# A change to a kernel

A Trainium2 kernel in raw Bass. Each change is traced through the code before it is run; then its result is given, and at the end why.

## The inputs

From the reference program:

~~~python
D_MODEL = 1024
BATCH = 1
SEQ = 256
DEPTH = 2
GRID_W = 64
CTX_LEN = 256
N_MIXERS = 2
RET_HEADS = 4
RET_QK_DIM = D_MODEL // RET_HEADS
RET_V_DIM = 2 * D_MODEL // RET_HEADS
RET_CHUNK = 128
NAT_HEAD_DIM = 32
NAT_HEADS = D_MODEL // NAT_HEAD_DIM
NAT_WIN_ROWS = 8
NAT_WIN_COLS = 16
MLP_HIDDEN = 4 * D_MODEL
ROPE_BASE = 10000.0
LN_EPS = 1e-5
DN_ALPHA = (2.0 * DEPTH) ** 0.25
DN_BETA = (8.0 * DEPTH) ** -0.25
N_RET_LAYERS = (DEPTH + 1) // 2
N_NAT_LAYERS = DEPTH // 2
PLE_DIM = 256
D_FF = 2752
M_HEADS = 4
M_HEAD_DIM = 256
M_WIDTH = M_HEADS * M_HEAD_DIM
M_CHUNK = 64
CONV_K = 4
A_Q_HEADS = 16
A_KV_HEADS = 4
A_HEAD_DIM = 64
A_GROUP = A_Q_HEADS // A_KV_HEADS
A_WIDTH = A_Q_HEADS * A_HEAD_DIM
A_KV_WIDTH = A_KV_HEADS * A_HEAD_DIM
WINDOW = 128
A_BLOCK = 128
EPS = 1e-6
N_IN = 4 * M_WIDTH + 2 * M_HEADS + A_WIDTH + 2 * A_KV_WIDTH + 2 * D_MODEL
_drawn_inputs = setup_inputs
def setup_inputs(seed=0):
    out = dict(first_inputs(seed))
    for name, value in second_inputs(seed + 1).items():
        if name != "x":
            out[name + "_2"] = value
    return out
def setup_inputs(seed=0):
    import zlib
    import numpy as np
    out = dict(_drawn_inputs(seed))
    spreads = {}
    factors = {'ada_b': 3.061,
     'nat_rpb': 8.0,
     'ffn1_norm_2': 3.969,
     'mix_norm_2': 3.4,
     'm_conv_b_2': 52.312,
     'm_igate_b_2': 200.0,
     'm_out_norm_2': 5.407,
     'a_q_norm_2': 8.0,
     'a_k_norm_2': 8.0,
     'a_sinks_2': 39.318,
     'ffn2_norm_2': 4.056,
     'ple_norm_2': 36.355}
    for name, (base, spread) in spreads.items():
        noise = np.random.default_rng([zlib.crc32(name.encode()), seed]).standard_normal(out[name].shape)
        drawn = base * np.exp(spread * noise) if base else spread * noise
        out[name] = jnp.asarray(drawn.astype(out[name].dtype))
    for name, factor in factors.items():
        out[name] = (out[name] * factor).astype(out[name].dtype)
    return out
~~~

## The kernel

This version passes the check below. Parts that the changes do not touch are left out, as marked.

~~~python
from contextlib import ExitStack
import numpy as np
import concourse.bass as bass
from concourse import mybir
F32 = mybir.dt.float32
F32R = mybir.dt.float32r
ALU = mybir.AluOpType
ACT = mybir.ActivationFunctionType
AX = mybir.AxisListType.X
P = 128
D = 1024
KT = D // P
T = 256
TT = T // P
BANK = 512
DEPTH = 2
# ... lines 17 to 35 left out
FF_LAST = 192
MH = 4
MHD = 256
AH = 16
AKV = 4
AHD = 64
CONV_K = 4
BIG = -1e30
RING = 3
N_LAYER_DMAS = 14
BLOCK = 2048
O_QK, O_V, O_O, O_I, O_AQ, O_AK, O_GM, O_GA = 0, 2048, 3072, 4096, 4104, 5128, 5640, 6664
C_ID, C_ROPE, C_WIN, C_PAIR, C_HEAD, C_ABS, C_REL, C_MF, C_MB, C_TRI = 0, 128, 264, 328, 330, 334, 718, 1102, 1486, 1870
# ... lines 49 to 77 left out
    def __init__(self, sem, name, unit=1):
        self.sem, self.name, self.unit = sem, name, unit
        self.sent = self.taken = 0
    def up(self):
        self.sent += self.unit
        return self.unit
# ... lines 84 to 88 left out
    def next(self, n=1):
        self.taken += n * self.unit
        return self.at(self.taken)
def build(nc, a, out):
    now = {"layer": 0}
    with ExitStack() as ctx:
# ... lines 95 to 100 left out
        psum = ctx.enter_context(nc.psum_tensor("psum", [P, 8, BANK], F32))
# ... lines 102 to 104 left out
        X = sb("X", [P, 4, D])
        with nc.sbuf_tensor("xh", [P, KT, 2 * T], F32R) as xh, nc.sbuf_tensor("xl", [P, KT, 2 * T], F32R) as xl:
            pass
        n_probT, x_rest = sb("n_probT", [P, N_BUFS, 2, 2 * T]), sb("x_rest", [P, KT, 2 * T])
        with nc.sbuf_tensor("yh", [P, 4096], F32R) as yh, nc.sbuf_tensor("yl", [P, 4096], F32R) as yl:
# ... lines 110 to 112 left out
        with nc.sbuf_tensor("W_fp32r", [P, 13200], F32R) as W_fp32r:
# ... lines 114 to 123 left out
        U = X[:, 2:4, :]
        psum_full = signal("psum_full")
# ... lines 126 to 128 left out
        dve_out = signal("dve_out")
        act_part = signal("act_part")
        dve_part = signal("dve_part")
        act_own = signal("act_own")
        dve_own = signal("dve_own")
# ... lines 134 to 185 left out
        bank = {"last": [None] * 8}
# ... lines 187 to 210 left out
        def filled(key):
            return psum_full.at(unit(key)["full"])
        def bank_of(key):
            return psum[:, unit(key)["bank"], :]
# ... lines 215 to 219 left out
        def take_block(pe, source, parts=(), shape=None):
# ... lines 221 to 225 left out
            view = lambda t: t[:, s % RING, :block["size"]].rearrange("p (a b) -> p a b", a=block["shape"][1])
# ... lines 227 to 239 left out
        def release(s, ins=None, key=None):
# ... lines 241 to 247 left out
        def view(lo, a_, b_):
            return W[:, lo:lo + a_ * b_].rearrange("p (a b) -> p a b", a=a_)
# ... lines 250 to 252 left out
        def ln_col(layer, j, k, kt=slice(0, KT)):
            c0 = KT * (2 * DEPTH * k + 2 * layer + j)
# ... lines 255 to 265 left out
        rv_hi, rs_hi = (W_fp32r[:, c0:c0 + n * m].rearrange("p (a b) -> p a b", a=n) for c0, n, m in ((6400, 4, RET_V), (10496, 6, T)))
        rv_lo = yh[:, 0:2048].rearrange("p (a b) -> p a b", a=4)
        rs_lo = yh[:, 2048:2048 + 6 * T].rearrange("p (a b) -> p a b", a=6)
        rq_hi, rk_hi, rq_lo, rk_lo = (yl[:, c0:c0 + 4 * T].rearrange("p (a b) -> p a b", a=2) for c0 in range(0, 16 * T, 4 * T))
        r_exp, r_swap = view(10496, 4, 384), view(12032, 2, T)
        mod_rows = [W[:, 12544:12544 + BANK], W[:, 10240:10240 + BANK]]
        def ada_sum(layer, part):
            if layer == 0:
                return view(4352, 2, D)
            return view(0, 2, D) if part < 2 else view(0, 1, D) if part < 4 else view(6400, 1, D)
        nq, nk, nv = view(0, KT, T), view(2048, KT, 2 * T), view(6144, 4, D)
        n_bias = [view(10752, 4, 384), X[:, 2:4, :].rearrange("p a n -> p (a n)")[:, 0:1536].rearrange("p (h n) -> p h n", h=4)] + \
            [x_rest[:, 0:6, :].rearrange("p a n -> p (a n)")[:, 1536 * k:1536 * (k + 1)].rearrange("p (h n) -> p h n", h=4) for k in range(2)]
        n_inv, n_out = W[:, 12288:12544], W[:, 12544:12800]
        tri = W[:, 0:384]
        l_rows, sink, gbias = W[:, 12976:13104], W[:, 13104:13120], W[:, 13120:13128]
        l_p = view(640, TT, 256)
        rowv = [W[0:MH, 1152 + 256 * n:1408 + 256 * n] for n in range(8)]
        qk_post, qk_pre = view(3200, 16, T), view(7296, 16, T + 3)
# ... lines 285 to 292 stand in the diff
        sig_m = n_prob_a.rearrange("p a b c -> p (a b c)").rearrange("p (t n) -> p t n", t=TT)
        qn, kn, kT, av = view(7296, TT, D), view(9344, TT, 512), view(1152, AKV, T), view(2176, TT, 256)
        qT = view(10368, KT, T)
        squares = [W[:, 12416:12928], W[:, 2688:3200]]
        a_probT = view(7296, 2 * A_BUFS, 512)
        a_spread, a_inv = U[:, 0, 0:BANK], [U[:, 0, BANK:2 * BANK], U[:, 1, 0:BANK]]
        a_mask, ident_r = xh[:, 6, T:2 * T], xh[:, 7, T:T + P]
        ones = small[:, 331:332]
        pTh, pTl, ple = xh[:, 6:8, T:2 * T], xl[:, 6:8, T:2 * T], view(5248, TT, D)
        f_tok = [view(1152 + 2 * BANK * k, TT, BANK) for k in range(2)]
# ... lines 303 to 318 left out
        def x_op(t):
            return lambda kt, tt: t[:, kt, tt * P:(tt + 1) * P]
# ... lines 321 to 332 left out
        def m_cols(h, k):
            return small[:, 96 + 16 * (h % 2) + 2 * k:98 + 16 * (h % 2) + 2 * k]
# ... lines 335 to 357 left out
        def _(pe):
# ... lines 359 to 372 left out
            def tokens_by_features(name, kts, col0, ncols, tts, oh, ol, owner, mkblock, split_k=None, after=None, ready=None, mid=None,
                                   each=None, chunks=None, order=None, late=None, parts=None):
                split_k = split_k or [(k, min(4, kts - k)) for k in range(0, kts, 4)]
                outs = {}
                for b, (c, i) in enumerate(order or [(c, i) for c in range(ncols // BANK) for i in range(len(split_k))]):
                    k0, kn_ = split_k[i]
                    stacked = parts and k0 + kn_ == kts
                    wh, wl, n = take_block(pe, mkblock(k0, kn_, col0 + (chunks[c] if chunks else c) * BANK, BANK),
                                           parts(c) if stacked else ())
                    for tt in tts:
                        if k0 == 0:
                            outs[c, tt] = open_unit(pe, (name, c, tt), owner)
                        for k in range(kn_):
                            kt = k0 + k
                            if ready and c == 0 and tt == tts[0]:
                                pe.wait_ge(out_of(ready(kt)), emptied(ready(kt)))
                            if late and kt == c == 0 and tt == tts[-1]:
                                pe.wait_ge(out_of(late), emptied(late))
                            if stacked and kt == kts - 1:
                                mm(outs[c, tt], oh(kt, tt), wh[:, k, :], False, False)
                                ins = mm(outs[c, tt], ol(kt, tt), wh[:, k, :], False, True)
                            else:
                                ins = mm3(outs[c, tt], oh(kt, tt), ol(kt, tt), wh[:, k, :], wl[:, k, :],
                                          kt == 0, kt == kts - 1)
                        if kt == kts - 1:
                            close_unit((name, c, tt), ins)
                        if mid and b == 0 and tt == tts[0]:
                            mid()
                        if each and tt != tts[-1]:
                            each(2 * b)
                    if kt < kts - 1:
                        release(n, ins)
                    else:
                        release(n, key=(name, c, tts[-1]))
                    if each:
                        each(2 * b + 1)
                    if after:
                        after(b)
# ... lines 411 to 494 left out
            def mlp(layer, tts, ready):
                n_tok = len(tts) * P
                for c in range(MLP_CHUNKS):
# ... lines 498 to 507 left out
                    features_by_tokens(("up", layer), c * D, KT, n_tok, "dve",
                                       lambda *k: wblock(a["mlp_w1"][layer], *k), base=c * KT,
                                       after=lambda b: (b in in_up and ask_modulation(1, c, in_up[b]), b in more_up and ask_modulation(1, 4, more_up[b]),
                                                        layer == 0 and last and b == 3 and modulation_rows(1, 4)),
                                       ready=ready if c == 0 else None)
                    tokens_by_features(("down", layer, c), KT, 0, D, tts, hid(yh, n_tok), hid(yl, n_tok), "dve",
                                       lambda k0, kn_, c0, cn: wblock(a["mlp_w2"][layer], c * KT + k0, kn_, c0, cn),
                                       after=lambda b: (b in in_down and ask_modulation(1, c, in_down[b]), last and in_last_down(b),
# ... lines 516 to 536 left out
            wb = lambda *k: wblock(a["ret_w_in"][0], *k)
# ... lines 538 to 542 left out
            for h in range(RET_HEADS):
# ... lines 544 to 549 left out
                tokens_by_features(("rv", h), KT, 2 * D + h * RET_V, RET_V, range(4), x_op(xh), x_op(xl), "dve", wb,
                                   after=lambda b: h == 0 and modulation(0, 2, 2 + b))
# ... lines 552 to 597 left out
            wb = lambda *k: wblock(a["nat_w_in"][0], *k)
# ... lines 599 to 670 left out
            def turn_x(name, us, source=None, after=None):
                if after:
                    pe.wait_ge(out_of(after), emptied(after))
# ... lines 674 to 767 left out
            def hybrid_layer(i):
# ... lines 769 to 773 left out
                wb = lambda *k: lblock(w, *k)
# ... lines 775 to 779 left out
                tokens_by_features("mq", KT, O_QK, 2 * D, range(2), x_op(xh), x_op(xl), "act", wb, ready=pairs_of("mx"),
                                   mid=lambda: turn_x("mx", (2, 3), after=(("fd", 1), 1, 1)),
                                   after=lambda b: b > 1 and b % 2 == 0 and turn_qk(b // 2 - 1), chunks=(0, 2, 1, 3))
# ... lines 783 to 789 left out
                def turn_gates(b):
# ... lines 791 to 794 left out
                    for tt in range(TT):
                        ins = mm(o[:, tt * 8:tt * 8 + 8], mif_rows[:, tt * P:(tt + 1) * P], ident[0:2 * MH, 0:2 * MH], True, True)
                    close_unit(("mifs",), ins)
                tokens_by_features("mv", KT, O_V, D, range(2), x_op(xh), x_op(xl), "dve", wb, after=turn_gates)
                pe.wait_ge(out_of(("mifs",)), emptied(("mifs",)))
                g8 = small[:, 64:80].rearrange("p (t g) -> p t g", t=TT)
                transposes(("mifT",), "dve", [g8[:, tt, c:c + MH] for c in (0, MH) for tt in range(TT)])
                tokens_by_features("mo", KT, O_O, D, range(2), x_op(xh), x_op(xl), "act", wb)
                pe.wait_ge(x_ready.sem, x_ready.next())
                pe.wait_ge(row_ready.sem, row_ready.next())
                o = open_unit(pe, ("mcol",), "dve")
                for n in range(4):
# ... lines 807 to 817 stand in the diff
                        for d in range(2):
                            ins = mm(o[:, lo:lo + T - t0], qk_post[:, 8 + 2 * h + d, s * P:(s + 1) * P],
                                     qk_post[:, 2 * h + d, t0:T], d == 0, d == 1)
                    close_unit(("ms", h), ins)
                def mvalues(h):
                    pe.wait_ge(out_of(("ms", h)), emptied(("ms", h)))
                    if h == 0:
                        pe.wait_ge(out_of(("mv", 1, 1)), emptied(("mv", 1, 1)))
# ... lines 826 to 844 stand in the diff
                def turn_qk_heads(b):
                    if b == 1:
                        pe.wait_ge(out_of(("aq", 1, 1)), emptied(("aq", 1, 1)))
                        for u in range(4):
                            transposes(("qT", u), "act", [qn[:, tt, kt * P:(kt + 1) * P] for kt in (2 * u, 2 * u + 1) for tt in range(TT)])
                    if b == 2:
                        pe.wait_ge(out_of(("ak", 0, 1)), emptied(("ak", 0, 1)))
                        for u in range(2):
                            transposes(("kT", u), "act", [kn[:, tt, j * P:(j + 1) * P] for j in (2 * u, 2 * u + 1) for tt in range(TT)])
                tokens_by_features("bm", KT, 0, D, range(2), hid(yh, T), hid(yl, T), "dve",
                                   lambda *k: lblock(a["w_branch_m_2"], *k), ready=ready, after=turn_qk_heads)
                pe.wait_ge(out_of(("kT", 1)), emptied(("kT", 1)))
                def ascores(n):
                    qt, c0, nh = a_heads(n)
                    h0, w_ = c0 - 16 * qt, P * (qt + 1)
# ... lines 860 to 879 left out
                def avalues(n):
# ... lines 881 to 885 left out
                    for i in range(2):
                        kv, s, lo = (2 * g + i, 0, i * T) if qt == 0 else (g, i, g % 2 * T)
# ... lines 888 to 926 left out
                tokens_by_features("wo", KT, 0, D, range(2), x_op(xh), x_op(xl), "dve",
                                   lambda *k: lblock(a["w_out_2"], *k), ready=pairs_of("mg"),
                                   mid=lambda: turn_x("mg", (2, 3), merged, ("ba", 1, 1)),
                                   after=lambda b: b == 2 and turn_x("f2", (0, 1), after=("wo", 0, 1)))
# ... lines 931 to 941 left out
                feed_forward(2, pairs_of("f2"), mid=lambda: turn_x("f2", (2, 3), after=("wo", 1, 1)),
                             after=lambda: turn_x("pl", (0, 1), after=(("fd", 2), 0, 1)))
# ... lines 944 to 950 left out
        def _(act):
            def act_(o, i, f=ACT.Copy, **k):
                return nc.scalar.activation(o, i, f, **k)
            def operand(key, dst, affine=()):
# ... lines 955 to 962 left out
                act_(dst, o if len(dst.shape) == 2 else o.rearrange("p (a b) -> p a b", a=dst.shape[1])).then_inc(act_part.sem, act_part.up())
# ... lines 964 to 1009 left out
                    act.wait_ge(psum_full.sem, filled((("up", layer), t)))
# ... lines 1011 to 1096 left out
            def nat_exp(n):
# ... lines 1098 to 1100 left out
                for j in range(2):
                    c = 8 * (n // 4) + 4 * (n // 2 % 2) + 2 * (n % 2) + j
                    act_(prob(n, j), psum[:, 2 * (n % 2) + j, :], ACT.Exp, scale=-1.0, bias=small[:, 192 + 2 * n + j:193 + 2 * n + j],
                         accum_out=small[:, 256 + c:257 + c]).then_inc(exp_done.sem, exp_done.up())
# ... lines 1105 to 1143 left out
            def gained(name, col, us):
                for u in us:
# ... lines 1146 to 1149 left out
                    ins.then_inc(act_part.sem, act_part.up())
            def operand_rms(name, col, final, between=None):
# ... lines 1152 to 1156 left out
                squares_of(1, final).then_inc(act_part.sem, act_part.up())
            def hidden_part(n, m):
# ... lines 1159 to 1163 left out
                ins.then_inc(act_part.sem, act_part.up())
            def feed_forward(n, at):
                for c in range(FF_CHUNKS):
                    for tt in range(TT):
                        if c == FF_CHUNKS - 1:
                            act.wait_ge(psum_full.sem, filled(("fu", n, c, tt)))
                            act_(f_tok[c % 2][:, tt, 0:FF_LAST], bank_of(("fu", n, c, tt))[:, 0:FF_LAST], ACT.Silu,
                                 scale=rms[tt]).then_inc(last_gated.sem, last_gated.up())
# ... lines 1172 to 1176 left out
                        act_(f_tok[c % 2][:, tt, :], o, ACT.Silu, scale=rms[tt]).then_inc(act_out.sem, act_out.up())
# ... lines 1178 to 1181 left out
            def hybrid_layer(i):
# ... lines 1183 to 1192 left out
                ins.then_inc(act_part.sem, act_part.up())
# ... lines 1194 to 1196 left out
                def qk_tokens(c):
                    for tt in range(TT):
                        act.wait_ge(psum_full.sem, filled(("mq", c, tt)))
                        act_(f_tok[c % 2][:, tt, :], bank_of(("mq", c, tt)), scale=rms[tt]).then_inc(act_out.sem, act_out.up())
# ... lines 1201 to 1209 left out
                def qk_silu(g):
                    act.wait_ge(dve_part.sem, dve_part.next())
                    x = qk_post[:, qk_tile(g):qk_tile(g) + 2, :]
                    act_(x, x, ACT.Silu).then_inc(conv_done.sem, conv_done.up())
                def values(c):
                    for tt in range(TT):
                        act.wait_ge(psum_full.sem, filled(("mv", c, tt)))
                        o = bank_of(("mv", c, tt)).rearrange("p (h n) -> p h n", h=2)
                        act_(v_hi[:, tt, 2 * c:2 * c + 2, 0:MHD], o, scale=rms[tt]).then_inc(value_high.sem, value_high.up())
# ... lines 1219 to 1229 left out
                act_(mif_rows, bank_of(("mif",))[0:2 * MH, 0:T]).then_inc(act_out.sem, act_out.up())
# ... lines 1231 to 1236 left out
                act.wait_ge(dve_part.sem, dve_part.next())
                act_(rowv[2], rowv[2], ACT.Exp).then_inc(act_own.sem, act_own.up())
                act.wait_ge(act_own.sem, act_own.now())
                act_(rowv[2], rowv[2], ACT.Ln, bias=1.0).then_inc(act_part.sem, act_part.up())
                act.wait_ge(dve_part.sem, dve_part.next())
                act_(rowv[7], rowv[5], ACT.Exp, scale=-1.0).then_inc(row_ready.sem, row_ready.up())
                for c in range(2):
                    for tt in range(TT):
                        act.wait_ge(psum_full.sem, filled(("mo", c, tt)))
                        dst = sig_o0[:, tt, :] if c == 0 else x_rest[:, 2 * tt:2 * tt + 2, T:2 * T]
                        o = bank_of(("mo", c, tt))
# ... lines 1248 to 1272 stand in the diff
                            act.wait_ge(psum_full.sem, filled(("hmT", u)))
                            o = bank_of(("hmT", u))
                            for j in range(2):
                                ins = act_(yh[:, (2 * u + j) * T:(2 * u + j + 1) * T], o[:, j * T:(j + 1) * T],
                                           scale=vt[:, V_MO + 2 * u + j:V_MO + 2 * u + j + 1])
                            ins.then_inc(act_part.sem, act_part.up())
                    for tt in range(TT):
                        act.wait_ge(psum_full.sem, filled((*name, tt)))
                        o = bank_of((*name, tt))
                        n = 512 if name[0] == "aq" else 256
                        if name[0] == "ak":
                            act_(av[:, tt, :], o[:, 256:512], scale=rms[tt])
                        if name != ("aq", 0):
                            act.wait_ge(squares_used.sem, squares_used.next())
                        act_(squares[tt][:, 0:n], o[:, 0:n], ACT.Square, scale=rms[tt]).then_inc(act_part.sem, act_part.up())
                act.wait_ge(squares_used.sem, squares_used.next(2))
                for u in range(4):
                    act.wait_ge(psum_full.sem, filled(("qT", u)))
                    o = bank_of(("qT", u)).rearrange("p (j t) -> p j t", j=2)
                    act_(qT[:, 2 * u:2 * u + 2, :], o, scale=vt[:, V_AQ:V_AQ + 1]).then_inc(act_out.sem, act_out.up())
                for u in range(2):
                    act.wait_ge(psum_full.sem, filled(("kT", u)))
                    o = bank_of(("kT", u)).rearrange("p (j t) -> p j t", j=2)
                    act_(kT[:, 2 * u:2 * u + 2, :], o, scale=vt[:, V_AK:V_AK + 1]).then_inc(act_out.sem, act_out.up())
                def softmax(n):
                    qt, c0, nh = a_heads(n)
# ... lines 1299 to 1302 left out
                    for j in range(2):
# ... lines 1304 to 1306 left out
                        for k in range(nh // 2):
                            c = c0 + 2 * k + j
                            ins = act_(a_buf(n, j)[:, k * w_:(k + 1) * w_], o[:, k * w_:(k + 1) * w_], ACT.Exp,
                                       scale=AHD ** -0.5, bias=small[:, 96 + c:97 + c], accum_out=small[:, 128 + c:129 + c])
# ... lines 1311 to 1320 left out
                def ahigh(u):
                    act.wait_ge(ascaled.sem, ascaled.next())
                    act_(a_out(yh, u), bank_of(("ao", u)).rearrange("p (k t) -> p k t", k=4)).then_inc(act_part.sem, act_part.up())
                def gate(c, tt):
                    act.wait_ge(psum_full.sem, filled(("ga", c, tt)))
                    act_(sig_g[:, tt, c * BANK:(c + 1) * BANK], bank_of(("ga", c, tt)), ACT.Sigmoid, scale=rms[tt]).then_inc(act_out.sem, act_out.up())
# ... lines 1327 to 1362 left out
                for c in range(2):
                    for tt in range(TT):
                        act.wait_ge(psum_full.sem, filled(("pg", c, tt)))
                        act_(sig_g[:, tt, c * BANK:(c + 1) * BANK], bank_of(("pg", c, tt)), ACT.Sigmoid, scale=rms[tt]).then_inc(act_out.sem, act_out.up())
# ... lines 1367 to 1374 left out
        def _(dve):
# ... lines 1376 to 1395 left out
            def keep_up(key, ahead=2, beyond=0):
                u = unit(key)
                while split["next"] < min(u["need"] + ahead, len(split_blocks)):
                    s = split["next"]
                    b = split_blocks[s]["block"]
                    x = ada_blocks[split["ada"]] if split["ada"] < len(ada_blocks) else None
                    if x and x["block"]["index"] < b["index"]:
                        if x["block"]["index"] >= u["taken"] + RING + beyond:
                            break
                        split["ada"] += 1
                        sum_ada(x)
                        continue
                    if b["index"] >= u["taken"] + RING + beyond:
                        break
                    split["next"] += 1
                    size = b["size"]
                    dve.wait_ge(raw_in[b["slot"]].sem, raw_in[b["slot"]].at(b["landed"]))
                    if s >= RING:
                        sig, val = split_blocks[s - RING]["release"]
                        dve.wait_ge(sig.sem, sig.at(val))
                    r = raw[:, b["slot"], :size]
                    if b["parts"] and b["shape"][1] == 2:
                        one, two, half = slice(0, size // 2), slice(size // 2, size), slice(0, P // 2)
                        v.tensor_copy(wgt_hi[:, s % RING, :size], r).then_inc(high_done.sem, high_done.up())
                        dve.wait_ge(high_done.sem, high_done.now())
                        v.tensor_tensor(wgt_lo[:, s % RING, one], r[:, one], wgt_hi[:, s % RING, one], ALU.subtract)
                        v.tensor_tensor(wgt_hi[half, s % RING, two], r[half, two], wgt_hi[half, s % RING, two],
                                        ALU.subtract).then_inc(split_done.sem, split_done.up())
                        continue
                    v.tensor_copy(wgt_hi[:, s % RING, :size], r).then_inc(high_done.sem, high_done.up())
                    dve.wait_ge(high_done.sem, high_done.now())
                    v.tensor_tensor(wgt_lo[:, s % RING, :size], r, wgt_hi[:, s % RING, :size], ALU.subtract).then_inc(split_done.sem, split_done.up())
# ... lines 1428 to 1445 left out
            def affine_x(name, kt, layer, part):
                dve.wait_ge(psum_full.sem, filled((name, kt)))
                o = bank_of((name, kt))
                for s in range(2):
                    sc, sh = (mod[:, layer, part + j, kt, s:s + 1] for j in (1, 0))
# ... lines 1451 to 1457 left out
            def affine_pair(name, u, cols):
                dve.wait_ge(psum_full.sem, filled((name, u)))
                o = bank_of((name, u))
                for j in range(2):
                    sc, sh = cols(2 * u + j)
# ... lines 1463 to 1470 left out
            def fold(layer, part):
                (l, j), _ = folds[layer, part]
                sc, sh, t = mod[:, layer, part + 1], mod[:, layer, part], small[:, 296:312].rearrange("p (k s) -> p k s", s=2)
# ... lines 1474 to 1479 left out
            def modulation(layer, part):
# ... lines 1481 to 1485 left out
                c0 = 16 + 48 * layer + 8 * part
# ... lines 1487 to 1595 left out
            for h in range(RET_HEADS):
# ... lines 1597 to 1604 left out
                for name, dst in (("rq", rq), ("rk", rk)):
                    for d in range(2):
# ... lines 1607 to 1610 left out
                        c0 = C_ROPE + 8 * d
# ... lines 1612 to 1623 left out
                    hi, lo = (rq_hi, rq_lo) if name == "rq" else (rk_hi, rk_lo)
# ... lines 1625 to 1637 left out
                for s in range(4):
# ... lines 1639 to 1642 left out
                    lo = P - P * u
# ... lines 1644 to 1724 left out
            def nat_out(b):
# ... lines 1726 to 1733 left out
                hi, lo = rows_of(yh[:, b * T:(b + 1) * T]), rows_of(yl[:, b * T:(b + 1) * T])
                v.tensor_copy(hi, turned(o[:, 0:T])).then_inc(dve_own.sem, dve_own.up())
                dve.wait_ge(dve_own.sem, dve_own.now())
                v.tensor_tensor(lo, turned(o[:, 0:T]), hi, ALU.subtract).then_inc(dve_out.sem, dve_out.up())
# ... lines 1738 to 1760 left out
            def mean_square():
                dve.wait_ge(act_part.sem, act_part.next())
                v.tensor_tensor(small[:, 84:86], small[:, 80:82], small[:, 82:84], ALU.add).then_inc(dve_own.sem, dve_own.up())
                dve.wait_ge(dve_own.sem, dve_own.now())
                v.tensor_scalar(small[:, 84:86], small[:, 84:86], 1.0 / D, EPS, ALU.mult, ALU.add).then_inc(var_ready.sem, var_ready.up())
            def add_to_x(name, factor, then, col):
                for c in range(2):
                    for tt in range(TT):
# ... lines 1769 to 1772 left out
                        v.scalar_tensor_tensor(out=x, in0=o, scalar=factor, in1=x,
                                                            op0=ALU.mult, op1=ALU.add).then_inc(dve_out.sem, dve_out.up())
                    gained(then, col, (2 * c, 2 * c + 1))
                mean_square()
            def feed_forward(n, at):
                def hidden_part(m):
# ... lines 1779 to 1782 left out
                    dve.wait_ge(act_part.sem, act_part.next())
                    for (lo, parts, cols), (hi, _, _) in zip(ff_parts(yl, xl, m), ff_parts(yh, xh, m)):
                        ins = v.tensor_tensor(lo, like(o[parts, cols], lo), hi, ALU.subtract)
                    ins.then_inc(dve_out.sem, dve_out.up())
                for c in range(FF_CHUNKS):
# ... lines 1788 to 1790 left out
                    for tt in range(TT):
# ... lines 1792 to 1796 left out
                        lo = 0
                        if c == FF_CHUNKS - 1:
                            dve.wait_ge(last_gated.sem, last_gated.next())
                            lo = FF_LAST
# ... lines 1801 to 1803 left out
                        v.scalar_tensor_tensor(out=f, in0=bank_of(key)[:, lo:lo + ff_width(c)], scalar=rms[tt], in1=f,
                                               op0=ALU.mult, op1=ALU.mult).then_inc(dve_out.sem, dve_out.up())
                hidden_part(2 * FF_CHUNKS - 2)
            def hybrid_layer(i):
# ... lines 1808 to 1821 left out
                def conv(g, key):
# ... lines 1823 to 1832 left out
                    ins.then_inc(dve_part.sem, dve_part.up())
# ... lines 1834 to 1847 left out
                ins.then_inc(dve_out.sem, dve_out.up())
                conv(5, ("mv", 0, 1))
                v.tensor_copy(v_hi[:, :, :, MHD:], ones.unsqueeze(2).unsqueeze(3).to_broadcast([P, TT, MH, 2]))
                for c in range(2):
                    for tt in range(TT):
# ... lines 1853 to 1855 left out
                        lo = v_lo[:, tt, c * BANK:(c + 1) * BANK].rearrange("p (h n) -> p h n", h=2)
                        v.scalar_tensor_tensor(out=lo, in0=o, scalar=rms[tt], in1=v_hi[:, tt, 2 * c:2 * c + 2, 0:MHD],
                                               op0=ALU.mult, op1=ALU.subtract).then_inc(dve_out.sem, dve_out.up())
                keep_up(("mifT",))
                dve.wait_ge(psum_full.sem, filled(("mifT",)))
                v.tensor_copy(W[0:MH, 1152:1664], bank_of(("mifT",))[0:MH, :]).then_inc(dve_out.sem, dve_out.up())
                dve.wait_ge(dve_out.sem, dve_out.now())
                v.scalar_tensor_tensor(out=rowv[2], in0=rowv[1], scalar=-1.0, in1=rowv[1], op0=ALU.mult, op1=ALU.min).then_inc(dve_part.sem, dve_part.up())
                v.memset(rowv[5], 0.0)
                v.tensor_copy(ident_r, ident)
                dve.wait_ge(act_part.sem, act_part.next())
                v.scalar_tensor_tensor(out=rowv[3], in0=rowv[1], scalar=0.0, in1=rowv[2], op0=ALU.min, op1=ALU.subtract).then_inc(dve_own.sem, dve_own.up())
# ... lines 1868 to 1870 left out
                v.tensor_tensor(rowv[4], rowv[0], rowv[1], ALU.subtract).then_inc(dve_own.sem, dve_own.up())
# ... lines 1872 to 1874 left out
                v.tensor_tensor(rowv[5], rowv[1], rowv[6], ALU.add).then_inc(dve_part.sem, dve_part.up())
                dve.wait_ge(dve_part.sem, dve_part.now())
                v.tensor_scalar(row_hi, rowv[6], -1.0, None, ALU.mult).then_inc(dve_own.sem, dve_own.up())
                dve.wait_ge(dve_own.sem, dve_own.now())
                v.scalar_tensor_tensor(out=row_lo, in0=rowv[6], scalar=-1.0, in1=row_hi, op0=ALU.mult, op1=ALU.subtract).then_inc(x_ready.sem, x_ready.up())
                keep_up(("mcol",))
                dve.wait_ge(psum_full.sem, filled(("mcol",)))
                v.tensor_copy(small[:, 192:208], bank_of(("mcol",))[:, 0:16]).then_inc(dve_out.sem, dve_out.up())
                dve.wait_ge(dve_out.sem, dve_out.now())
                def decay(h):
                    keep_up(("mb", h))
                    dve.wait_ge(psum_full.sem, filled(("mb", h)))
# ... lines 1887 to 1906 stand in the diff
                    dens = [bank_of(("mn", h, tt))[:, MHD:MHD + 1] for tt in range(TT)]
                    for tt in range(TT):
                        e = small[:, 200 + h + 4 * tt:201 + h + 4 * tt]
                        ins = v.scalar_tensor_tensor(out=m_cols(h, 0)[:, tt:tt + 1], in0=dens[tt], scalar=-1.0, in1=e, op0=ALU.mult, op1=ALU.max)
                    ins.then_inc(dve_own.sem, dve_own.up())
                    dve.wait_ge(dve_own.sem, dve_own.now())
                    for tt in range(TT):
                        c = m_cols(h, 0)[:, tt:tt + 1]
# ... lines 1915 to 1917 left out
                    v.reciprocal(m_cols(h, 1), m_cols(h, 0)).then_inc(dve_part.sem, dve_part.up())
                def variances(h):
                    dve.wait_ge(act_part.sem, act_part.next())
                    v.tensor_scalar(m_cols(h, 3), m_cols(h, 2), 1.0 / MHD, EPS, ALU.mult, ALU.add).then_inc(var_ready.sem, var_ready.up())
                def outputs(h):
                    keep_up(("mn", h, 1), 1)
                    dve.wait_ge(rstd_dve.sem, rstd_dve.next())
                    v.tensor_tensor(m_cols(h, 5), m_cols(h, 1), m_cols(h, 4), ALU.mult).then_inc(dve_own.sem, dve_own.up())
                    dve.wait_ge(dve_own.sem, dve_own.now())
                    if h == 0:
                        dve.wait_ge(out_of(("mo", 1, 1)), emptied(("mo", 1, 1)))
                    cols = slice(h * MHD, (h + 1) * MHD)
                    for tt in range(TT):
                        v.scalar_tensor_tensor(out=U[:, tt, cols], in0=bank_of(("mn", h, tt))[:, 0:MHD], scalar=m_cols(h, 5)[:, tt:tt + 1],
                                               in1=sig_o(tt, h), op0=ALU.mult, op1=ALU.mult).then_inc(val_out.sem, val_out.up())
                dve.wait_ge(tri_in.sem, tri_in.at(16))
# ... lines 1934 to 1949 stand in the diff
                    if name[0] == "ak":
                        for u in range(4):
                            low_scaled(("hmT", u), (V_MO + 2 * u, V_MO + 2 * u + 1),
                                       lambda j: yl[:, (2 * u + j) * T:(2 * u + j + 1) * T], lambda j: yh[:, (2 * u + j) * T:(2 * u + j + 1) * T])
                    for tt in range(TT):
                        keep_up((*name, tt))
                        dve.wait_ge(psum_full.sem, filled((*name, tt)))
                        dve.wait_ge(act_part.sem, act_part.next())
# ... lines 1958 to 1961 left out
                    keep_up((*name, 1), 3)
                    dve.wait_ge(rstd_dve.sem, rstd_dve.next())
                    for tt in range(TT):
                        r = small[:, 264 + 8 * tt:264 + 8 * tt + nh].unsqueeze(2).to_broadcast([P, nh, AHD])
                        x = bank_of((*name, tt))[:, 0:nh * AHD].rearrange("p (h d) -> p h d", d=AHD)
                        if name[0] == "aq":
                            dst = qn[:, tt, name[1] * BANK:(name[1] + 1) * BANK].rearrange("p (h d) -> p h d", d=AHD)
                            v.scalar_tensor_tensor(out=dst, in0=x, scalar=rms[tt], in1=r, op0=ALU.mult, op1=ALU.mult).then_inc(dve_out.sem, dve_out.up())
                        else:
                            dst = kn[:, tt, :].rearrange("p (h b d) -> p h b d", b=2, d=AHD)
                            v.scalar_tensor_tensor(out=dst[:, :, 0, :], in0=x, scalar=rms[tt], in1=r, op0=ALU.mult, op1=ALU.mult)
                            v.scalar_tensor_tensor(out=dst[:, :, 1, :], in0=x, scalar=rms[tt], in1=r, op0=ALU.mult,
                                                   op1=ALU.mult).then_inc(dve_out.sem, dve_out.up())
                dve.wait_ge(out_of(("gm", 1, 1)), emptied(("gm", 1, 1)))
                for c in range(2):
                    for tt in range(TT):
# ... lines 1978 to 1980 left out
                        v.tensor_tensor(merged[:, tt, cols], bank_of(("bm", c, tt)), sig_m[:, tt, cols], ALU.mult).then_inc(dve_out.sem, dve_out.up())
                v.tensor_scalar(small[:, 232:248], sink, -1.0, None, ALU.mult).then_inc(dve_own.sem, dve_own.up())
                dve.wait_ge(dve_own.sem, dve_own.now())
                def rowmax(n):
                    qt, c0, nh = a_heads(n)
# ... lines 1986 to 1998 left out
                def aturned(n):
# ... lines 2000 to 2004 left out
                    v.tensor_copy(a_turned(n, 1), bank_of(("at", n, 1))).then_inc(dve_out.sem, dve_out.up())
# ... lines 2006 to 2022 left out
                def alow(u):
                    dve.wait_ge(act_part.sem, act_part.next())
                    v.tensor_tensor(a_out(yl, u), bank_of(("ao", u)).rearrange("p (k t) -> p k t", k=4), a_out(yh, u), ALU.subtract).then_inc(val_out.sem, val_out.up())
# ... lines 2026 to 2050 left out
                for c in range(2):
                    for tt in range(TT):
# ... lines 2053 to 2058 left out
                        v.tensor_tensor(merged[:, tt, cols], o, merged[:, tt, cols], ALU.add).then_inc(dve_out.sem, dve_out.up())
# ... lines 2060 to 2062 left out
                dve.wait_ge(act_part.sem, act_part.next())
                v.tensor_tensor(pTl, bank_of(("pT",)).rearrange("p (a b) -> p a b", a=2), pTh, ALU.subtract).then_inc(val_out.sem, val_out.up())
# ... lines 2065 to 2086 left out
        def _(pool):
# ... lines 2088 to 2091 left out
            def ln_table(layer, j, dst=ln_gb):
                if dst is ln_gb:
                    pool.wait_ge(tab_free.sem, tab_free.next())
                for k, x in enumerate((a["ln_g"], a["ln_b"])):
                    pool.dma_start(dst[:, k, :], x[layer, j:j + 1, :].to_broadcast([P, D])).then_inc(ln_in.sem, ln_in.up())
# ... lines 2097 to 2216 left out
~~~

## The check

Each version is built for the chip and then run in the instruction-level simulator with its race detector on. The run must end, and the outputs must be finite and agree with the reference within bounds. A version can fail by a data race, a semaphore race, a deadlock, NaN or inf, wrong values, a read of memory that it has not written, or a refusal by the build. The simulator fills memory that was never written with NaN and refuses most reads of bytes that still belong to an earlier tile.

## Change 1, to the kernel above

~~~diff
--- before.py
+++ after.py
@@ -285,8 +285,8 @@
         v_hi = yl[:, 0:TT * MH * (MHD + 2)].rearrange("p (t h n) -> p t h n", t=TT, h=MH)
         v_lo = yh[:, 0:TT * D].rearrange("p (t n) -> p t n", t=TT)
         sig_o0 = view(9352, TT, BANK)
-        m_arg = view(11440, 2, 384)
-        ms_hi, ms_lo = (t[:, c0:c0 + 768].rearrange("p (a b) -> p a b", a=2) for t, c0 in ((W_fp32r, 12208), (yl, 2064)))
+        m_arg = view(11440, MH, 384)
+        ms_hi, ms_lo = (t[:, c0:c0 + 384 * MH].rearrange("p (a b) -> p a b", a=MH) for t, c0 in ((yl, 2064), (W_fp32r, 11440)))
         row_hi, row_lo = (W_fp32r[0:MH, 1152 + 256 * n:1408 + 256 * n] for n in (2, 3))
         mif_rows = W[0:2 * MH, 11440:11440 + T]
         sig_g, merged = view(3200, TT, D), view(5248, TT, D)
@@ -807,11 +807,12 @@
                     ins = mm(o[:, MH * n:MH * (n + 1)], rowv[4 if n < 2 else 7][:, (n % 2) * P:(n % 2 + 1) * P],
                              ident[0:MH, 0:MH], True, True)
                 close_unit(("mcol",), ins)
-                def mscores(h):
+                def mdecay(h):
                     o = open_unit(pe, ("mb", h), "dve")
                     one = ident_r[0:MH, h:h + 1].to_broadcast([MH, P])
                     mm(o[:, 0:T], one, row_hi, True, False)
                     close_unit(("mb", h), mm(o[:, 0:T], one, row_lo, False, True))
+                def mscores(h):
                     pe.wait_ge(conv_done.sem, conv_done.at(8 * i + (3, 4, 7, 8)[h]))
                     o = open_unit(pe, ("ms", h), "dve")
                     for lo, s, t0 in ((0, 0, 0), (T, 1, P)):
@@ -826,19 +827,25 @@
                     for tt in range(TT):
                         o = open_unit(pe, ("mn", h, tt), "val")
                         for n, lo in enumerate((0,) if tt == 0 else (P, T)):
-                            sh, sl = ms_hi[:, h % 2, lo:lo + P], ms_lo[:, h % 2, lo:lo + P]
+                            sh, sl = ms_hi[:, h, lo:lo + P], ms_lo[:, h, lo:lo + P]
                             mm(o[:, 0:MHD + 2], sh, v_hi[:, n, h, :], n == 0, False)
                             mm(o[:, 0:MHD], sh, v_lo[:, n, h * MHD:(h + 1) * MHD], False, False)
                             ins = mm(o[:, 0:MHD + 2], sl, v_hi[:, n, h, :], False, n == tt)
                         close_unit(("mn", h, tt), ins)
-                def head_step(h):
-                    mvalues(h)
-                    if h + 2 < MH:
-                        mscores(h + 2)
+                def head_step(b):
+                    if b == 0:
+                        mdecay(2)
+                        mdecay(3)
+                        mscores(2)
+                        mscores(3)
+                    else:
+                        mvalues(b - 1)
+                mdecay(0)
+                mdecay(1)
                 mscores(0)
                 mscores(1)
                 tokens_by_features("gm", KT, O_GM, D, range(2), x_op(xh), x_op(xl), "act", wb, after=head_step)
-                tokens_by_features("aq", KT, O_AQ, D, range(2), x_op(xh), x_op(xl), "dve", wb)
+                tokens_by_features("aq", KT, O_AQ, D, range(2), x_op(xh), x_op(xl), "dve", wb, after=lambda b: b == 0 and mvalues(MH - 1))
                 pe.wait_ge(out_of(("mn", MH - 1, 1)), emptied(("mn", MH - 1, 1)))
                 ready = features_of("hmT", U, range(2))
                 tokens_by_features("ak", KT, O_AK, BANK, range(2), x_op(xh), x_op(xl), "dve", wb)
@@ -1248,25 +1255,25 @@
                         act_(dst, o if c == 0 else o.rearrange("p (j t) -> p j t", j=2), ACT.Sigmoid, scale=rms[tt]).then_inc(act_out.sem, act_out.up())
                 def decay(h):
                     act.wait_ge(out_of(("mb", h)), emptied(("mb", h)))
-                    act_(m_arg[:, h % 2, :], m_arg[:, h % 2, :], ACT.Exp).then_inc(act_part.sem, act_part.up())
+                    act_(m_arg[:, h, :], m_arg[:, h, :], ACT.Exp).then_inc(act_part.sem, act_part.up())
                 decay(0)
                 decay(1)
                 qk_silu(6)
                 qk_silu(7)
+                decay(2)
+                decay(3)
                 for h in range(MH):
-                    act.wait_ge(psum_full.sem, filled(("mn", h, 1)))
-                    act.wait_ge(dve_part.sem, dve_part.next())
-                    for tt in range(TT):
-                        ins = act_(U[:, tt, h * MHD:(h + 1) * MHD], bank_of(("mn", h, tt))[:, 0:MHD], ACT.Square, scale=m_cols(h, 1)[:, tt:tt + 1],
-                                   accum_out=m_cols(h, 2)[:, tt:tt + 1])
-                    ins.then_inc(act_part.sem, act_part.up())
-                    if h + 2 < MH:
-                        decay(h + 2)
                     if h % 2 == 0:
                         c = h // 2
                         for tt in range(TT):
                             act.wait_ge(psum_full.sem, filled(("gm", c, tt)))
                             act_(sig_m[:, tt, c * BANK:(c + 1) * BANK], bank_of(("gm", c, tt)), ACT.Sigmoid, scale=rms[tt]).then_inc(act_out.sem, act_out.up())
+                    act.wait_ge(psum_full.sem, filled(("mn", h, 1)))
+                    act.wait_ge(dve_part.sem, dve_part.next())
+                    for tt in range(TT):
+                        ins = act_(U[:, tt, h * MHD:(h + 1) * MHD], bank_of(("mn", h, tt))[:, 0:MHD], ACT.Square, scale=m_cols(h, 1)[:, tt:tt + 1],
+                                   accum_out=m_cols(h, 2)[:, tt:tt + 1])
+                    ins.then_inc(act_part.sem, act_part.up())
                 for name in (("aq", 0), ("aq", 1), ("ak", 0)):
                     if name[0] == "ak":
                         for u in range(4):
@@ -1887,20 +1894,20 @@
                     o = bank_of(("mb", h))
                     a0, a1 = small[:, 192 + h:193 + h], small[:, 196 + h:197 + h]
                     t_ = tri[:, 0:P]
-                    r = m_arg[:, h % 2, :]
+                    r = m_arg[:, h, :]
                     v.scalar_tensor_tensor(out=r[:, 0:P], in0=o[:, 0:P], scalar=a0, in1=t_, op0=ALU.add, op1=ALU.add)
                     v.tensor_scalar(r[:, P:T], o[:, P:T], a0, None, ALU.add)
                     v.scalar_tensor_tensor(out=r[:, T:T + P], in0=o[:, P:T], scalar=a1, in1=t_, op0=ALU.add, op1=ALU.add).then_inc(dve_out.sem, dve_out.up())
                 def scores(h):
                     dve.wait_ge(psum_full.sem, filled(("ms", h)))
                     dve.wait_ge(act_part.sem, act_part.next())
-                    x = m_arg[:, h % 2, :]
+                    x = m_arg[:, h, :]
                     v.scalar_tensor_tensor(out=x, in0=bank_of(("ms", h))[:, 0:384], scalar=1.0 / 16.0, in1=x,
                                            op0=ALU.mult, op1=ALU.mult).then_inc(dve_own.sem, dve_own.up())
                     dve.wait_ge(dve_own.sem, dve_own.now())
-                    v.tensor_copy(ms_hi[:, h % 2, :], x).then_inc(dve_own.sem, dve_own.up())
+                    v.tensor_copy(ms_hi[:, h, :], x).then_inc(dve_own.sem, dve_own.up())
                     dve.wait_ge(dve_own.sem, dve_own.now())
-                    v.tensor_tensor(ms_lo[:, h % 2, :], x, ms_hi[:, h % 2, :], ALU.subtract).then_inc(dve_out.sem, dve_out.up())
+                    v.tensor_tensor(ms_lo[:, h, :], x, ms_hi[:, h, :], ALU.subtract).then_inc(dve_out.sem, dve_out.up())
                 def denominators(h):
                     keep_up(("mn", h, 1))
                     dve.wait_ge(psum_full.sem, filled(("mn", h, 1)))
@@ -1934,16 +1941,18 @@
                 v.tensor_copy(a_mask, tri[:, P:3 * P])
                 for h in range(2):
                     decay(h)
+                for h in range(2):
                     scores(h)
                 conv(6, ("ms", 1))
                 conv(7, ("ms", 1))
+                for h in range(2, MH):
+                    decay(h)
+                for h in range(2, MH):
+                    scores(h)
                 for h in range(MH):
                     denominators(h)
-                    if h + 2 < MH:
-                        decay(h + 2)
+                    keep_up(("mn", h, 1), 3)
                     variances(h)
-                    if h + 2 < MH:
-                        scores(h + 2)
                     outputs(h)
                 for name in (("aq", 0), ("aq", 1), ("ak", 0)):
                     nh = 8 if name[0] == "aq" else AKV
~~~

### Trace

1. Hunks in order.
 - Views: `m_arg` grows to four heads at W 11440. `ms_hi` moves to `yl` 2064 and `ms_lo` to `W_fp32r` 11440, four heads each.
 - PE: `mscores` splits into `mdecay` and `mscores`, and `mvalues` indexes `h`. `head_step` is rescheduled: b=0 issues decay and scores 2 and 3, and b=1..3 issue values 0..2. Values 3 go into "aq" b=0.
 - ACT: `decay(2)` and `decay(3)` come before the head loop, and the gm sigmoids move ahead of the squares. Semaphores are `act_part` and `act_out`.
 - DVE `decay` and `scores`: indices become `h`.
 - DVE order: decays 0,1; scores 0,1; conv 6,7; decays 2,3; scores 2,3; then the head loop, with an added `keep_up(("mn", h, 1), 3)`.

2. Extents. `m_arg` is 4×384 = 1536 columns, W 11440..12976. That is exactly the old `m_arg` plus the old `ms_hi` (12208+768 = 12976). `l_rows` starts at 12976, so there is no overlap, and W has 13200 columns. `ms_hi` is `yl` 2064..3600 of 4096. `v_hi` takes 2·4·258 = 2064 columns, so it ends where `ms_hi` starts.

3. Does `ms_lo` lying on `m_arg` lose data? The paired use of `rs_hi` at 10496 in `W_fp32r` and `r_exp` in W treats the two names as one region. For head h the addresses are equal: 11440+384h. The last use of x as x is `v.tensor_tensor(ms_lo[:, h, :], x, ms_hi[:, h, :], ALU.subtract)`, which reads and writes the same element positions, fully overlapped and not shifted. The copy into `ms_hi` precedes it behind `dve.wait_ge(dve_own.sem, dve_own.now())`. Each head has its own slot, so no later decay lands on a live `ms_lo`. The aliasing is harmless.

4. Who else writes these bytes? `squares[0]` is W 12416..12928, inside heads 2 and 3. ACT writes it first for ("aq",0), after `filled(("aq", 0, 0))`. "aq" has KT=8, hence blocks of four: b=0 is c=0, k 0..3, and b=1 closes ("aq",0,0). `mvalues(3)` is issued after b=0, ahead of that closing matmul. The Trainium skill's tensor engine page states that matmuls start and complete in program order, so the wait covers the `ms_lo` reads.
 `qT` (10368..12416) is written after transposes that follow ("aq",1,1), later still. `conv` reads `qk_pre`, which ends at 7296+16·259 = 11440, exactly below `m_arg`.

5. `yl` 2832..3600 is the newly claimed range. Its earlier reader, the layer-1 feed-forward on PE, precedes "mq" and the scores on the PE queue, and `scores(0)` waits `filled(("ms", 0))`. Later, `low_scaled` for "hmT" writes only `yl` 0..2048, after a psum wait on transposes issued behind `mvalues(3)`. `alow` is later again. Some Pool lines are left out; no printed line touches this range meanwhile.

6. Do drain counts follow unit order? PE opens with owner "dve": mcol, mb0, mb1, ms0, ms1, mb2, mb3, ms2, ms3, then aq. DVE raises `dve_out` in the order mcol copy, decay 0, decay 1, scores 0, 1, decay 2, 3, scores 2, 3. The sequences are identical. The "act" units gm(0,0), (0,1), (1,0), (1,1) match the sigmoids at h=0 and h=2. The "val" units mn go by h on both sides.

7. `act_part`: ACT raises decay 0, 1, 2, 3, then squares 0..3. DVE takes scores 0, 1, 2, 3, then variances 0..3. `qk_silu` raises `conv_done`, so it does not shift the count. `dve_part`: DVE raises conv 6, conv 7, then reciprocals; ACT takes `qk_silu(6)`, `qk_silu(7)`, then the squares. These match too.

8. Can the new order deadlock? `mscores(2)` waits `conv_done` 8i+7, from `qk_silu(6)`, which needs conv 6. DVE runs conv 6 after scores 1, whose units PE closed before gm. ACT reaches `decay(2)` after silu 7, and DVE decay 2 needs only mb2, which PE issues ahead of `mscores(2)`. ACT then takes gm(0,·), closed in b=1 before mn(0,·), and afterwards mn0. At h=2, gm(1,·) closes in b=3, before mn2. No cycle appears.

9. PSUM reuse. The allocator is left out; under rotation over eight banks, with mb0 at 0: gm00, gm01 take 4, 5; mb2, mb3 take 6, 7; ms2, ms3 reuse mb0, mb1; mn0 reuses ms0, ms1; gm1 reuses gm0's; mn1 reuses mb2, mb3; mn2 reuses ms2, ms3; aq0 reuses mn0's; mn3 reuses gm1's. Each predecessor's drain precedes, on ACT or DVE, anything needing the successor. For gm10 it is the sigmoid that ACT now runs first at h=0. For aq00 it is `outputs(0)`, which needs no unit closed after mn0. For mn3 it is the h=2 sigmoids, whose producers close in b=3.

10. Weight ring. Let gm blocks be n0..n0+3 and aq start at n0+4. `keep_up(("mcol",))` has need n0 and splits n0, n0+1, so b=0 and b=1 are fed. `decay(2)` has need n0+1 and reaches n0+2. At h=0 the ahead-3 call has need n0+2 and splits up to n0+4, whose slot was n0+1: its closing matmul precedes mn0, already waited for. The index test n0+4 < n0+2+3 holds. At h=2, n0+6 reuses n0+3, released by gm(1,1), before mn2; aq b=0 is n0+4, split at h=0, and so ready before `mvalues(3)`. At h=3, n0+7 reuses aq b=0, whose `release(n, ins)` comes before `after(b)`. No wait is on future work.

11. Small columns and U. `m_cols` still alternates by h%2; `denominators(h+2)` follows `outputs(h)` on DVE, and `outputs` waits `rstd_dve`. The square scratch in U is overwritten by `outputs(h)` only after the square's `act_part`. PE's `pe.wait_ge(out_of(("mn", MH - 1, 1)), ...)` still stands before `features_of("hmT", ...)`, and mn3 is opened in aq ahead of it.

12. The earlier sigmoid writes `sig_m`, in the n_prob storage. Its printed reader is the merge with "bm", much later; no printed line uses that storage between gm(0,·) and mn0.

13. Operands. Both matmul sides stay F32R, views are [128,128] stationary slices, and ACT and DVE write SBUF. The riskiest access is `squares[0]` over `ms_lo` heads 2 and 3, closed by `filled(("aq", 0, 0))` behind `mvalues(3)`. The in-place `ms_lo` closes by equal addresses. No fault was found; the forecast is a pass, with residual doubt in the unseen allocator and loader.

Verdict before the run: it passes the check (chance of passing: 86 in 100).

### Result

The version passed the check. It also gave the right result on a Trainium2 chip.

## Why change 1 passed

A near version failed with a data race:

~~~text
PsumBankConflict: PSUM bank conflict (core 0): PE WRITE(psum) and the earlier DVE READ(psum) both use PSUM bank 7, partitions 0-31, and nothing orders them: the earlier instruction is DVE instruction #1354 and engine PE is only synchronized with DVE instructions through #1353.
[cut]
~~~

From that version to this one:

~~~diff
--- before.py
+++ after.py
@@ -808,9 +808,10 @@
                              ident[0:MH, 0:MH], True, True)
                 close_unit(("mcol",), ins)
-                def mscores(h):
+                def mdecay(h):
                     o = open_unit(pe, ("mb", h), "dve")
                     one = ident_r[0:MH, h:h + 1].to_broadcast([MH, P])
                     mm(o[:, 0:T], one, row_hi, True, False)
                     close_unit(("mb", h), mm(o[:, 0:T], one, row_lo, False, True))
+                def mscores(h):
                     pe.wait_ge(conv_done.sem, conv_done.at(8 * i + (3, 4, 7, 8)[h]))
                     o = open_unit(pe, ("ms", h), "dve")
@@ -834,8 +835,12 @@
                 def head_step(b):
                     if b == 0:
+                        mdecay(2)
+                        mdecay(3)
                         mscores(2)
                         mscores(3)
                     else:
                         mvalues(b - 1)
+                mdecay(0)
+                mdecay(1)
                 mscores(0)
                 mscores(1)
@@ -1937,4 +1942,5 @@
                 for h in range(2):
                     decay(h)
+                for h in range(2):
                     scores(h)
                 conv(6, ("ms", 1))
~~~

The easiest place to break was the count on `dve_out`. The definitions of `open_unit`, `close_unit` and `emptied` are not printed, but each call of `open_unit` names an owner for its unit, and the counts come out right only if DVE drains its units in the order PE closes them.

The passing version opens mb0, mb1, ms0, ms1, then gm(0,0) and gm(0,1), which ACT owns, then mb2, mb3, ms2, ms3. DVE runs decay 0, 1, scores 0, 1, decay 2, 3, scores 2, 3. The split into `mdecay` and `mscores`, the calls `mdecay(2)`, `mdecay(3)` ahead of `mscores(2)`, and the second `for h in range(2):` keep the two sequences equal.

The near version opened mb2, ms2, mb3, ms3, while DVE still ran decay 2, decay 3, scores 2, scores 3. The increment counted for ms2 then came from `decay(3)`, so a PE wait for that bank passed one drain early. The message fits: PE is synchronized through #1353, likely the last instruction of `decay(3)`, and #1354 is likely the read of `bank_of(("ms", h))` in `scores(2)`. The writer is likely gm(1,1). Heads 0 and 1 matched in both versions.

The PSUM page says the hardware does not arbitrate such a collision but raises an error, and colliding reads mostly get wrong data. The near version on a chip: not run.

The trace in hindsight. The forecast was right. Step 6 decided it: it listed the PE open order and the DVE drain order and found them identical, which is exactly what the near version lacked. Recounted: `m_arg` 11440 + 4·384 = 12976; `ms_hi` 2064 + 1536 = 3600; `qk_pre` 7296 + 16·259 = 11440; bank successors in step 9 are eight units apart. Step 9 rested on an assumed rotation, step 10 on an unprinted `need` and `release`, step 5 on unprinted Pool lines and step 12 on the unprinted n_prob view. The pass settles those doubts for this schedule, and the chip run agrees, without showing the allocator's code.

To carry over. When units that share one drain semaphore are reordered on the producer or the consumer, write out the close order on PE and the increment order on DVE side by side; one swapped pair lets a bank's wait pass on another unit's increment.
